# A change to a kernel

A Trainium2 kernel in raw Bass. Each change is traced through the code before it is run; then its result is given, and at the end why.

## The inputs

From the reference program:

~~~python
D_MODEL = 1024
BATCH = 1
SEQ = 1024
DEPTH = 1
DEC_BATCH = 1
DEC_SEQ = 32
PAST_LEN = 512
CHUNK = 64
N_HEADS = 16
N_KV_HEADS = 4
HEAD_DIM = 64
GROUP = N_HEADS // N_KV_HEADS
ROT_DIM = HEAD_DIM // 4
ROPE_THETA = 500000.0
WINDOW = 128
WIN_CHUNKS = WINDOW // CHUNK
ATTN_SCALE = HEAD_DIM ** -0.5
LRU_WIDTH = D_MODEL
LRU_BLOCKS = 16
LRU_BLOCK_DIM = LRU_WIDTH // LRU_BLOCKS
LRU_C = 8.0
CONV_W = 4
D_FF = -(-8 * D_MODEL // (3 * 256)) * 256
Q_W = N_HEADS * HEAD_DIM
KV_W = N_KV_HEADS * HEAD_DIM
N_IN = Q_W + 2 * KV_W + 2 * LRU_WIDTH + 2 * D_MODEL
IN_SPLITS = (Q_W, Q_W + KV_W, Q_W + 2 * KV_W, Q_W + 2 * KV_W + LRU_WIDTH, Q_W + 2 * KV_W + 2 * LRU_WIDTH)
RMS_EPS = 1e-6
NEG_INF = -1e30
kernel_name = "hybrid_swa_sink_rglru_streaming_step"
_drawn_inputs = setup_inputs
def setup_inputs(seed: int = 0) -> dict:
    key = jax.random.key(seed)
    ks = jax.random.split(key, 26)
    f32 = jnp.float32
    nrm = lambda k, shape, s: jax.random.normal(k, shape, f32) * s
    u = jax.random.uniform(ks[16], (DEPTH, LRU_WIDTH), f32, minval=0.9, maxval=0.999)
    base = u ** (1.0 / LRU_C)
    lru_lambda = jnp.log(base) - jnp.log1p(-base)
    return {
        "x_prompt": nrm(ks[0], (BATCH, SEQ, D_MODEL), 1.0),
        "x_sample": nrm(ks[1], (DEC_BATCH, DEC_SEQ, D_MODEL), 1.0),
        "cache_k": nrm(ks[2], (DEPTH, DEC_BATCH, WINDOW, N_KV_HEADS, HEAD_DIM), 1.0),
        "cache_v": nrm(ks[3], (DEPTH, DEC_BATCH, WINDOW, N_KV_HEADS, HEAD_DIM), 1.0),
        "state_conv": nrm(ks[4], (DEPTH, DEC_BATCH, CONV_W - 1, LRU_WIDTH), 1.0),
        "state_lru": nrm(ks[5], (DEPTH, DEC_BATCH, LRU_WIDTH), 0.5),
        "attn_norm": 1.0 + nrm(ks[6], (DEPTH, D_MODEL), 0.05),
        "w_in": nrm(ks[7], (DEPTH, D_MODEL, N_IN), D_MODEL ** -0.5),
        "q_norm": 1.0 + nrm(ks[8], (DEPTH, HEAD_DIM), 0.05),
        "k_norm": 1.0 + nrm(ks[9], (DEPTH, HEAD_DIM), 0.05),
        "sinks": nrm(ks[10], (DEPTH, N_HEADS), 0.5),
        "conv_w": nrm(ks[11], (DEPTH, CONV_W, LRU_WIDTH), CONV_W ** -0.5),
        "conv_b": nrm(ks[12], (DEPTH, LRU_WIDTH), 0.01),
        "w_rg": nrm(ks[13], (DEPTH, LRU_BLOCKS, LRU_BLOCK_DIM, LRU_BLOCK_DIM), LRU_BLOCK_DIM ** -0.5),
        "b_rg": nrm(ks[14], (DEPTH, LRU_WIDTH), 0.01),
        "w_ig": nrm(ks[15], (DEPTH, LRU_BLOCKS, LRU_BLOCK_DIM, LRU_BLOCK_DIM), LRU_BLOCK_DIM ** -0.5),
        "b_ig": nrm(ks[17], (DEPTH, LRU_WIDTH), 0.01),
        "lru_lambda": lru_lambda,
        "w_attn_out": nrm(ks[18], (DEPTH, Q_W, D_MODEL), Q_W ** -0.5),
        "w_lru_out": nrm(ks[19], (DEPTH, LRU_WIDTH, D_MODEL), LRU_WIDTH ** -0.5),
        "w_o": nrm(ks[20], (DEPTH, D_MODEL, D_MODEL), D_MODEL ** -0.5),
        "ffn_norm": 1.0 + nrm(ks[21], (DEPTH, D_MODEL), 0.05),
        "w_gate_up": nrm(ks[22], (DEPTH, D_MODEL, 2 * D_FF), D_MODEL ** -0.5),
        "w_down": nrm(ks[23], (DEPTH, D_FF, D_MODEL), D_FF ** -0.5),
    }
def setup_inputs(seed=0):
    import zlib
    import numpy as np
    out = dict(_drawn_inputs(seed))
    spreads = {}
    factors = {'q_norm': 8.0, 'sinks': 64.0, 'b_rg': 23.002, 'b_ig': 8.0}
    for name, (base, spread) in spreads.items():
        noise = np.random.default_rng([zlib.crc32(name.encode()), seed]).standard_normal(out[name].shape)
        drawn = base * np.exp(spread * noise) if base else spread * noise
        out[name] = __import__('jax').numpy.asarray(drawn.astype(out[name].dtype))
    for name, factor in factors.items():
        out[name] = (out[name] * factor).astype(out[name].dtype)
    return out
~~~

## The kernel

This version passes the check below. Parts that the changes do not touch are left out, as marked.

~~~python
import math
from contextlib import ExitStack
import numpy as np
import concourse.bass as bass
from concourse import mybir
D = 1024
SEQ, DEC = 1024, 32
T = SEQ + DEC
PAST = 512
CHUNK, WINDOW, HD, KVH = 64, 128, 64, 4
ROT, THETA = HD // 4, 500000.0
FF = 2816
EPS = 1e-6
P = 128
KC = D // P
NB = 3
BW = T // NB
CONV = 4
XPW = T + 2 * (CONV - 1)
SX0, SX1 = SEQ + CONV - 1, SEQ + 2 * (CONV - 1)
GROUPS = KVH
FFI = FF // P // 2
UW = 1024
KV_CACHED = CHUNK
# ... lines 25 to 31 stand in the diff
C_GAIN = C_VEC + KC * NV_IN
C_SINK = C_GAIN + 2
C_END = C_SINK + D // P
HT = 32
def unit_shape(u):
    if u == AU - 1:
        return DEC, KV_CACHED + DEC, SEQ
    return CHUNK, min(u + 1, 2) * CHUNK, u * CHUNK
class Count:
    def __init__(self):
        self.at, self.reg = 0, None
    def add(self, n=1):
        self.at += n
    def enter(self, reg, first, per):
        self.entry, self.first, self.per, self.reg = self.at, first, per, reg
        self.at -= per * first
    def leave(self, trips):
        assert self.at == self.entry - self.per * self.first + self.per, "the loop's body advances by `per`"
        self.at, self.reg = self.entry + self.per * trips, None
    def value(self, plus=0):
        return self.at + plus if self.reg is None else self.reg * self.per + (self.at + plus)
class Job:
    def __init__(self, bank, before, after, unit, done):
        self.bank, self.before, self.after, self.unit, self.done = bank, before, after, unit, done
class Plan:
# ... lines 57 to 66 stand in the diff
        else:
            done = (self.job_done, self.jobs.value(1))
        job = Job(b, u.value(), u.value(1), self.units.value(), done)
        u.add()
# ... lines 71 to 88 stand in the diff
    ALU, ACT, AX = mybir.AluOpType, mybir.ActivationFunctionType, mybir.AxisListType
    kt_dram = nc.dram_tensor("kt_scratch", [KVH * HD, KW], f32, kind="Internal").ap()
    v_dram = nc.dram_tensor("v_scratch", [T, KVH * HD], f32, kind="Internal").ap()
    mb_dram = nc.dram_tensor("mb_scratch", [KC, P, T], f32, kind="Internal").ap()
    ta_dram = nc.dram_tensor("ta_scratch", [KC, P, T], f32, kind="Internal").ap()
    def blk(n):
        return slice(n * BW, (n + 1) * BW)
    ctx = ExitStack()
    with ctx:
        def tensor(stack, name, shape, dt=f32):
            return stack.enter_context(nc.sbuf_tensor(name, shape, dt))
        def sem(name):
            return ctx.enter_context(nc.semaphore(name))
# ... lines 102 to 105 left out
        wh = tensor(ctx, "wh", [P, 2, UW], f32r)
        wl = tensor(ctx, "wl", [P, 2, UW], f32r)
        acc = tensor(ctx, "acc", [P, KC, T])
        acth = tensor(ctx, "acth", [P, KC, T], f32r)
        actl = tensor(ctx, "actl", [P, KC, T], f32r)
# ... lines 111 to 121 left out
        with ExitStack() as s:
# ... lines 123 to 131 left out
            pl = tensor(s, "pl", [P, 2, T], f32r)
            tail = tensor(s, "tail", [P, KC, 8])
            vst = tensor(s, "vst", [P, 2, KVH * HD])
        with ExitStack() as s:
# ... lines 136 to 144 stand in the diff
            rt1 = tensor(s, "rt1", [P, BW])
            rt2 = tensor(s, "rt2", [P, BW])
            kst = tensor(s, "kst", [P, 2, BW])
            tg = tensor(s, "tg", [P, 3, BW])
            pr = tensor(s, "pr", [P, 3, 2, P])
            pt = tensor(s, "pt", [P, 2, 2 * P])
            o32 = tensor(s, "o32", [P, 2, 2, CHUNK])
            snk = tensor(s, "snk", [P, 2, 2])
            sm = tensor(s, "sm", [P, 3, 6, 2])
# ... lines 154 to 162 left out
        with ExitStack() as s:
            sg = tensor(s, "sg", [P, NB, BW])
            tu = tensor(s, "tu", [P, 2, BW])
        hh = acth[:, 0:4, :].rearrange("p (s c) t -> p s c t", s=2)
# ... lines 167 to 172 stand in the diff
        free = [sem(f"bank_free{i}") for i in range(6)]
        vec_done, sp_act = sem("vectors_done"), sem("softplus_exp")
        xsq_done, xss_done, xstd_done, xrec_done = sem("x_squared"), sem("x_sumsq"), sem("x_std"), sem("x_rstd")
        x32_done, xh_done, xl_done, zero_done = sem("x_normed"), sem("x_high"), sem("x_low"), sem("acc_zeroed")
        vg_done, pad_done, conv_done, tail_done = sem("lru_vectors"), sem("conv_pads"), sem("conv_taps"), sem("tails")
        xch_done, xcl_done, a_done, tau_done = sem("conv_high"), sem("conv_low"), sem("lru_a"), sem("lru_tau")
        ix_done, aa_done, msq_done, mult_done = sem("lru_gated_x"), sem("lru_a_squared"), sem("lru_mult_squared"), sem("lru_mult")
        one_done, b_done, h_done, prod_done = sem("lru_first_mult"), sem("lru_b"), sem("lru_h"), sem("lru_product")
        ph_done, pl_done = sem("product_high"), sem("product_low")
        v_stored, kv_stored, cs_loaded = [sem(f"v_stored{i}") for i in range(2)], sem("kv_stored"), sem("rope_loaded")
        ss_done, rot_done, std_done = sem("qk_sumsq"), sem("qk_rotated"), sem("qk_std")
        rot_used, t1_done, rsum_done, rrec_done, rh_done, rope_done = (
            sem("rope_sin"), sem("rope_cos"), sem("rope_sum"), sem("qk_rstd"), sem("rope_head0"), sem("rope_done"))
        k_stored = [sem(f"k_stored{i}") for i in range(2)]
        gb_done, mb_stored = sem("lru_gated"), [sem(f"mb_stored{i}") for i in range(2)]
        kvg_loaded = sem("kv_group_loaded")
        snk_done = sem("sinks_done")
        s_done, t_done, o_done = sem("scores_done"), sem("probs_transposed"), sem("attended")
        mx_done, nm0_done, nm_done = sem("row_max"), sem("neg_max"), sem("sink_less_max")
        exp_done, den_done, rc_done, p_done = sem("exp_done"), sem("denominator"), sem("denominator_inverse"), sem("probs_done")
        pt_done, o32_done, oh_done, ol_done = sem("probs_t_copied"), sem("o_copied"), sem("o_high"), sem("o_low")
        ta_stored = [sem(f"ta_stored{i}") for i in range(NB)]
        mg_loaded = [sem(f"merge_loaded{i}") for i in range(5)]
        mg1_done, mg2_done, mh_done, ml_done = sem("merge_a"), sem("merged"), sem("merged_high"), sem("merged_low")
        xr_loaded = [sem(f"x_again{n}") for n in range(NB)]
        x1_done, n2h_done, x1sq_done, n2l_done, ssum_done = sem("x1_done"), sem("n2_high"), sem("x1_squared"), sem("n2_low"), sem("x1_sumsq")
        ssall_done, std2_done, rstd2_done = sem("x1_sumsq_all"), sem("x1_std"), sem("x1_rstd")
# ... lines 200 to 203 left out
        def wait(eng, s, value):
            if isinstance(value, int):
                if value > 0:
                    eng.wait_ge(s, value)
            else:
                v = eng.to_reg(value) if eng is nc.gpsimd else eng.snap(value)
                eng.wait_ge(small_in_s, 16)
                eng.wait_ge(s, v)
        @block.gpsimd
        def _(pool):
# ... lines 214 to 227 left out
        def _(pe):
            plan = Plan(job_done, unit_done)
            def mm(*args, **kw):
                return nc.tensor.matmul(*args, **kw)
            def weights(slot_check=0):
                wait(pe, split_done, 2 * plan.units.value(1 + slot_check))
# ... lines 234 to 237 left out
            def dense(slot, rh, rl, before=None, each=None):
                weights()
                for n in range(NB):
                    job = plan.take(last=n == NB - 1)
                    if before:
                        before(n)
                    wait(pe, free[job.bank], job.before)
                    out = bank[job.bank][:, 0:BW]
                    for k in range(KC):
                        w = slice(k * P, (k + 1) * P)
                        i1 = mm(out, wh[:, slot, w], rh[:, k, blk(n)], start=k == 0, stop=False)
                        if each:
                            each()
                        i2 = mm(out, wh[:, slot, w], rl[:, k, blk(n)], start=False, stop=False)
                        if each:
                            each()
                        i3 = mm(out, wl[:, slot, w], rh[:, k, blk(n)], start=False, stop=k == KC - 1)
                        if k == KC - 1:
                            i3.then_inc(job.done[0], 1)
                        if each:
                            each()
            def down(rh, rl, after_first=None):
                for half in range(2):
                    weights()
                    for ml in range(4):
                        for n in range(NB):
                            job = plan.take(last=ml == 3 and n == NB - 1)
                            wait(pe, free[job.bank], job.before)
                            out = bank[job.bank][:, 0:BW]
                            for k in range(2):
                                w = slice(k * 512 + ml * P, k * 512 + (ml + 1) * P)
                                mm(out, wh[:, half, w], rh[:, k, blk(n)], start=k == 0, stop=False)
                                mm(out, wh[:, half, w], rl[:, k, blk(n)], start=False, stop=False)
                                i3 = mm(out, wl[:, half, w], rh[:, k, blk(n)], start=False, stop=k == 1)
                            i3.then_inc(job.done[0], 1)
                        if half == 0 and ml == 0 and after_first:
                            after_first()
# ... lines 275 to 309 left out
            for t in range(9):
# ... lines 311 to 313 left out
                wait(pe, free[job.bank], job.before)
                out, c0 = bank[job.bank][:, 0:KVH * HD], min(t * P, T - P)
                for k in range(KC):
                    w, x = slice(k % 4 * 256, k % 4 * 256 + 256), slice(c0, c0 + P)
                    mm(out, acth[:, k, x], wh[:, k // 4, w], start=k == 0, stop=False)
                    mm(out, acth[:, k, x], wl[:, k // 4, w], start=False, stop=False)
                    i = mm(out, actl[:, k, x], wh[:, k // 4, w], start=False, stop=k == KC - 1)
                    if t == 8 and k == 3:
# ... lines 322 to 329 stand in the diff
                mm(aux1[:, 0:BW], perm, qsb[:, k % 2, :], start=True, stop=True).then_inc(rot_done, 1)
            def qk(base, late=None):
                for i in range(2):
                    weights()
                    for n in range(NB):
                        job = plan.take(last=n == NB - 1)
                        wait(pe, free[job.bank], job.before)
                        out = bank[job.bank][:, 0:BW]
                        for k in range(KC):
                            w = slice(k * P, (k + 1) * P)
                            mm(out, wh[:, i, w], acth[:, k, blk(n)], start=k == 0, stop=False)
                            mm(out, wh[:, i, w], actl[:, k, blk(n)], start=False, stop=False)
                            i3 = mm(out, wl[:, i, w], acth[:, k, blk(n)], start=False, stop=k == KC - 1)
# ... lines 343 to 412 stand in the diff
                for slot in range(2):
                    dense(slot, acth, actl)
            plan.end(KC // 2)
            def sumsq2():
                for n in range(NB):
                    if n == 2:
                        pe.wait_ge(std2_done, 1)
                    mm((aux0, aux1)[n % 2][:, 0:BW], ones, ssum[:, blk(n)], start=True, stop=True).then_inc(ssall_done, 1)
# ... lines 421 to 440 left out
        def _(act):
# ... lines 442 to 462 left out
            def lru_front(g, first):
# ... lines 464 to 487 left out
                for i in range(2):
                    wait(act, xcl_done, 2 * g + i + 1)
                    for gate in range(2):
                        for n in range(NB):
                            job = plan.take(last=gate == 1 and n == NB - 1)
                            wait(act, *job.done)
                            dst = (xp, ti)[gate][:, i, blk(n)]
# ... lines 495 to 511 left out
            def skip_down():
                for k in range(2 * 4 * NB):
                    plan.take(last=k % (4 * NB) == 4 * NB - 1)
# ... lines 515 to 559 left out
            def qk_root(base, k):
                wait(act, ss_done, base + k + 1)
                wait(act, rope_done, base + k - 1)
                f(qstd[:, k % 2, :], aux0[:, 0:BW], ACT.Sqrt, scale=1.0 / HD, bias=EPS).then_inc(std_done, 1)
            def store_k(k):
                act.wait_ge(rope_done, k + 1)
                n, slot, rows = k % NB, k % 2, slice(k // NB * P, (k // NB + 1) * P)
# ... lines 567 to 581 left out
            for k in range(6):
# ... lines 583 to 585 left out
                else:
                    qk_root(6, k - 1)
                if k < 2:
                    store_k(4 + k)
            def load_group(g):
# ... lines 591 to 597 stand in the diff
                                 (vgr[0:KV_CACHED, AU - 1, :], vc_in[WINDOW - KV_CACHED:WINDOW, cols]),
                                 (vgr[KV_CACHED:KV_CACHED + DEC, AU - 1, :], v_dram[SEQ:T, cols])):
                    act.dma_start(dst, src).then_inc(kvg_loaded, 16)
# ... lines 601 to 623 stand in the diff
                    wait(act, t_done, n0 + i - 1)
                    if i >= 3:
                        wait(act, o_done, n0 + i - 3)
# ... lines 627 to 632 stand in the diff
                    q, k, _ = unit_shape(i)
                    r = i % 3
                    wait(act, nm_done, n0 + i + 1)
# ... lines 636 to 663 stand in the diff
                    for k in range(6):
# ... lines 665 to 677 stand in the diff
                act.dma_start(mg[:, m % 5, 1, :], mb_dram[m]).then_inc(mg_loaded[m % 5], 16)
            for n in range(NB):
                act.wait_ge(ta_stored[n], 16 * KC)
            for i in range(2):
                act.wait_ge(mb_stored[i], 16 * KC // 2)
            act.wait_ge(ol_done, AU * GROUPS)
# ... lines 684 to 731 left out
        def _(dve):
            plan = Plan(job_done, unit_done)
            V = nc.vector
            stt = V.scalar_tensor_tensor
# ... lines 736 to 775 left out
            def skip(jobs, per_unit=NB):
                for n in range(jobs):
                    plan.take(last=n % per_unit == per_unit - 1)
            def add_down(half, ms=range(4)):
                for ml in ms:
                    for n in range(NB):
                        job = plan.take(last=ml == 3 and n == NB - 1)
                        wait(dve, *job.done)
                        a = acc[:, 4 * half + ml, blk(n)]
                        V.tensor_tensor(a, bank[job.bank][:, 0:BW], a, ALU.add).then_inc(free[job.bank], 1)
                return job
# ... lines 787 to 851 left out
            jobs = [None, None]
# ... lines 853 to 872 left out
            def rope(base, k):
# ... lines 874 to 881 left out
                wait(dve, std_done, base + k + 1)
                V.reciprocal(qstd[:, k % 2, :], qstd[:, k % 2, :]).then_inc(rrec_done, 1)
                wait(dve, rsum_done, base + k + 1)
                wait(dve, rrec_done, base + k + 1)
            def rope_k(k):
                rope(0, k)
                if k >= 2:
                    dve.wait_ge(k_stored[k % 2], 16 * {2: 1, 3: 1, 4: 5, 5: 2}[k])
                V.tensor_tensor(kst[:, k % 2, :], rt1[:, :], qstd[:, k % 2, :], ALU.mult).then_inc(rope_done, 1)
# ... lines 891 to 950 stand in the diff
                    wait(dve, exp_done, n0 + i)
                    V.tensor_tensor(sm[rows, r, 5, :], sm[rows, r, 3, :], sm[rows, r, 4, :], ALU.add).then_inc(den_done, 1)
                    wait(dve, den_done, n0 + i)
                    V.reciprocal(sm[rows, r, 5, :], sm[rows, r, 5, :]).then_inc(rc_done, 1)
                    wait(dve, rc_done, n0 + i)
                    V.tensor_tensor(pr[rows, r, :, 0:k], pr[rows, r, :, 0:k],
                                    sm[rows, r, 5, :].rearrange("p (h k) -> p h k", k=1).to_broadcast([2 * q, 2, k]),
                                    ALU.mult).then_inc(p_done, 1)
                if 0 <= i - 4 < AU:
                    q, _, q0 = unit_shape(i - 4)
# ... lines 961 to 985 stand in the diff
                    .then_inc(ml_done, 1)
            for m in range(KC):
                job = add_down(m // 4, [m % 4])
                dve.wait_ge(free[job.bank], job.after)
                dve.wait_ge(mg_loaded[m % 5], 32 * (m // 5 + 1))
                stt(mg[:, m % 5, 0, :], mg[:, m % 5, 0, :], 1.0, acc[:, m, :], ALU.add, ALU.mult).then_inc(mg1_done, 1)
# ... lines 992 to 1056 left out
            for m in range(KC):
                start = plan.bank
                add_down(m // 4, [m % 4])
                last = (start + NB - 1) % 6
                final_jobs.append((last, plan.uses[last].value()))
        @block.sync
        def _(sp):
# ... lines 1064 to 1073 left out
            for m in range(KC):
                b, uses = final_jobs[m]
# ... lines 1076 to 1085 left out
def weight_units(w):
    w_in, wao, wlo, wo = w["w_in"][0], w["w_attn_out"][0], w["w_lru_out"][0], w["w_o"][0]
    wgu, wd, wr, wi = w["w_gate_up"][0], w["w_down"][0], w["w_rg"][0], w["w_ig"][0]
    q0, k0, v0, x0, y0, a0 = 0, D, D + KVH * HD, D + 2 * KVH * HD, 2 * D + 2 * KVH * HD, 3 * D + 2 * KVH * HD
    b0 = a0 + D
    def cols(m, c0):
        return m[:, c0:c0 + P].reshape(KC, P, P).transpose(1, 0, 2).reshape(P, UW)
    def rows(m, pair):
        part = m[pair * 2 * P:(pair + 1) * 2 * P].reshape(2, P, 2, 512)
        return [part[:, :, h].transpose(1, 0, 2).reshape(P, UW) for h in range(2)]
# ... lines 1096 to 1109 left out
    units = front(0)
    for g in range(1, GROUPS):
        units += front(g) + rows(wlo, g - 1)
    units += [w_in[h * 512:(h + 1) * 512, v0:v0 + KVH * HD].reshape(4, P, KVH * HD).transpose(1, 0, 2).reshape(P, UW)
              for h in range(2)]
    units += rows(wlo, GROUPS - 1)
# ... lines 1116 to 1125 stand in the diff
        units += hidden(i) + rows(wd, i - 1)
    units += rows(wd, FFI - 1)
    return np.stack(units)
def by_feature(a):
    a = np.moveaxis(a, -1, 0)
    return np.moveaxis(a.reshape((KC, P) + a.shape[1:]), 0, 1)
def rope_tables():
# ... lines 1133 to 1137 left out
    return np.stack([np.tile(cos, (2, 1)), np.tile(sin, (2, 1))], 1)
def constants():
    blk, perm = np.zeros((P, P), np.float32), np.zeros((P, P), np.float32)
# ... lines 1141 to 1147 left out
def kernel(**inputs):
    import concourse.bacc as _bacc
    from concourse.bass_utils import run_bass_kernel_spmd as _run
    a = {k: np.asarray(v) for k, v in inputs.items()}
# ... lines 1152 to 1159 stand in the diff
        "small": small,
        "x": np.ascontiguousarray(by_feature(x)),
        "rope": rope_tables(),
        "weights": weight_units(a),
# ... lines 1164 to 1169 left out
    args = [nc.dram_tensor(f"in_{k}", v.shape, mybir.dt.float32, kind="ExternalInput").ap() for k, v in arrays.items()]
    args += [nc.dram_tensor(f"out_{k}", s, mybir.dt.float32, kind="ExternalOutput").ap() for k, s in outs.items()]
# ... lines 1172 to 1180 left out
~~~

## The check

Each version is built for the chip and then run in the instruction-level simulator with its race detector on. The run must end, and the outputs must be finite and agree with the reference within bounds. A version can fail by a data race, a semaphore race, a deadlock, NaN or inf, wrong values, a read of memory that it has not written, or a refusal by the build. The simulator fills memory that was never written with NaN and refuses most reads of bytes that still belong to an earlier tile. The race detector takes semaphore waits and drains, with what follows from them, as order. Queue order serves between TensorE's matmuls and transposes, except in the row-tile case below; on another engine it does not order a compute instruction's write after an earlier compute instruction's read, whatever the distance. It also counts as data races, when nothing orders them, two engines on one PSUM bank and 32-partition quadrant, reads included; two matmuls from different row tiles of one tiling mode into one bank and quadrant; and two Pool instructions in which different Q7 cores both read or both write the same 16 partitions, the cores being counted from each operand's start partition. A wait on an engine's compute instruction covers its earlier compute instructions. Most reads of SBUF or PSUM bytes last written under another tensor's name are refused, padding included.

## Change 1, to the kernel above

~~~diff
--- before.py
+++ after.py
@@ -25,7 +25,9 @@
 KW = SEQ + KV_CACHED + DEC
 AU = SEQ // CHUNK + 1
 ASLOTS = AU + 3
-SLOT_MM = 7
+SIDE_MM = 4 * 3 * KC * NB
+START_MM, SLOT_MM = 28, 13
+RING_A = 4
 (V_G1, V_G2, V_W0, V_W1, V_W2, V_W3, V_CB, V_BR, V_BI, V_LAM, V_S0, V_S1, V_S2, V_H0, V_SP, V_NSP) = range(16)
 NV_IN, NV = 14, 16
 C_ID, C_ONE, C_BLK, C_PERM, C_VEC = 0, P, 2 * P, 3 * P, 4 * P
@@ -57,10 +59,12 @@
     def __init__(self, job_done, unit_done):
         self.job_done, self.unit_done = job_done, unit_done
         self.uses = [Count() for _ in range(6)]
-        self.jobs, self.units, self.bank = Count(), Count(), 0
+        self.jobs, self.units, self.bank, self.banks = Count(), Count(), 0, 6
+    def ring(self, banks):
+        self.bank, self.banks = 0, banks
     def take(self, last=False):
         b = self.bank
-        self.bank = (b + 1) % 6
+        self.bank = (b + 1) % self.banks
         u = self.uses[b]
         if last:
             done = (self.unit_done, self.units.value(1))
@@ -71,18 +75,22 @@
         (self.units if last else self.jobs).add()
         return job
     def loop(self, reg, first, jobs, units):
-        for u in self.uses:
-            u.enter(reg, first, jobs // 6)
+        for u in self.uses[:self.banks]:
+            u.enter(reg, first, jobs // self.banks)
         self.jobs.enter(reg, first, jobs - units)
         self.units.enter(reg, first, units)
     def end(self, trips):
-        for c in [*self.uses, self.jobs, self.units]:
+        for c in [*self.uses[:self.banks], self.jobs, self.units]:
             c.leave(trips)
+def side_down(plan, k):
+    return plan.take(last=k in (KC * NB - 5, KC * NB - 1))
+def steps_before(mm):
+    return min(max((mm - START_MM) // SLOT_MM + 1, 0), ASLOTS)
 L_FRONT = 6
 N_UNITS = GROUPS * (L_FRONT + 2) + 2 + 2 + 2 + KC + (GROUPS - 1) * 6 + 4 + KC + FFI * 6
 JOBS_L = 4 * NB + 4 * NB + KC * NB
-JOBS_A = 2 * NB + 2 * NB + KC * NB
-KVG_DMAS = 16 * 6
+JOBS_A = KC * NB + 2 * NB + 2 * NB
+KVG_DMAS = 16 * 7
 JOBS_F = 2 * (4 * NB + KC * NB)
 def build(nc, small_in, x_in, cs_in, w_in, kc_in, vc_in, y_out, kp_out, vp_out, ks_out, vs_out, tail_out):
     f32, f32r = mybir.dt.float32, mybir.dt.float32r
@@ -136,9 +144,9 @@
             oh = tensor(s, "oh", [P, 2, T], f32r)
             ol = tensor(s, "ol", [P, 2, T], f32r)
             cs = tensor(s, "cs", [P, 2, T])
-            kg = tensor(s, "kg", [HD, KW])
+            kg = tensor(s, "kg", [P, KW])
             vgr = tensor(s, "vgr", [P, AU, HD])
-            qt = tensor(s, "qt", [HD, 2, 2 * T])
+            qt = tensor(s, "qt", [P, 2 * T])
             qsb = tensor(s, "qsb", [P, 2, BW])
             qsq = tensor(s, "qsq", [P, 2, BW])
             qstd = tensor(s, "qstd", [P, 2, BW])
@@ -167,6 +175,7 @@
         hl = actl[:, 0:4, :].rearrange("p (s c) t -> p s c t", s=2)
         bank = [ctx.enter_context(nc.psum_tensor(f"bank{i}", [P, 512], f32)) for i in range(8)]
         aux0, aux1 = bank[6], bank[7]
+        sbank = bank[RING_A:RING_A + 2]
         small_in_s, x_in_s = sem("small_loaded"), [sem(f"x_loaded{n}") for n in range(NB)]
         raw_loaded = [sem(f"weights_loaded{i}") for i in range(2)]
         split_done, unit_done, job_done = sem("weights_split"), sem("unit_done"), sem("job_done")
@@ -322,8 +331,8 @@
                         i.then_inc(unit_done, 1)
                 i.then_inc(job.done[0], 1)
             lru_down(GROUPS - 1)
-            def qk_aux(base, k, job):
-                wait(pe, free[job.bank], job.after)
+            def qk_aux(base, k, b, after):
+                wait(pe, free[b], after)
                 wait(pe, std_done, base + k)
                 mm(aux0[:, 0:BW], blkones, qsq[:, k % 2, :], start=True, stop=True).then_inc(ss_done, 1)
                 wait(pe, rot_used, base + k)
@@ -343,70 +352,101 @@
                         i3.then_inc(job.done[0], 1)
                         if late:
                             qk_aux(*late)
-                        late = (base, NB * i + n, job)
+                        late = (base, NB * i + n, job.bank, job.after)
                 return late
             late = qk(0)
             late = qk(6, late)
-            for m in range(KC):
+            for m in range(KC - 2):
                 dense(m % 2, acth, actl)
                 if m == 0:
                     qk_aux(*late)
-            def values(u):
-                q, k, _ = unit_shape(u)
-                mm(aux0[0:HD, 256:256 + 4 * q], vgr[0:k, u, :], pt[0:k, u % 2, 0:4 * q],
-                   start=True, stop=True).then_inc(o_done, 1)
             def attention_step(g, i):
                 n0 = g * AU
                 if 0 <= i - 2 < AU:
                     q, k, _ = unit_shape(i - 2)
                     wait(pe, p_done, n0 + i - 1)
-                    wait(pe, pt_done, n0 + i - 2)
+                    if i >= 3:
+                        wait(pe, pt_done, n0 + i - 2)
                     for h in range(2):
                         x = nc.tensor.transpose(aux1[0:k, h * 2 * q:(h + 1) * 2 * q], pr[0:2 * q, (i - 2) % 3, h, 0:k],
                                                 ident[0:2 * q, 0:2 * q])
                     x.then_inc(t_done, 1)
-                if i < AU or i >= 3:
-                    wait(pe, exp_done, n0 + min(i, AU))
-                    wait(pe, o32_done, n0 + max(i - 3, 0))
-                if 0 <= i - 3 < AU:
-                    wait(pe, pt_done, n0 + i - 2)
-                if i == AU - 1:
-                    values(i - 3)
                 if i < AU:
                     q, k, q0 = unit_shape(i)
                     k0 = q0 + q - k if i < AU - 1 else SEQ
+                    if i >= 2:
+                        wait(pe, exp_done, n0 + i - 1)
                     for h in range(2):
-                        x = mm(aux0[0:2 * q, h * P:h * P + k], qt[:, h, 2 * q0:2 * (q0 + q)], kg[:, k0:k0 + k],
-                               start=True, stop=True)
+                        rows = slice(h * HD, (h + 1) * HD)
+                        x = mm(sbank[i % 2][0:2 * q, h * P:h * P + k], qt[rows, 2 * q0:2 * (q0 + q)],
+                               kg[rows, k0:k0 + k], start=True, stop=True)
                     x.then_inc(s_done, 1)
-                if 0 <= i - 3 < AU and i != AU - 1:
-                    values(i - 3)
-            def group(g, last):
-                wait(pe, rope_done, 6 * g + 12)
-                wait(pe, kvg_loaded, KVG_DMAS * (g + 1))
+                if 0 <= i - 3 < AU:
+                    q, k, _ = unit_shape(i - 3)
+                    wait(pe, pt_done, n0 + i - 2)
+                    if i >= 4:
+                        wait(pe, o32_done, n0 + i - 3)
+                    for h in range(2):
+                        x = mm(aux0[h * HD:(h + 1) * HD, 0:2 * q], vgr[0:k, i - 3, :],
+                               pt[0:k, (i - 3) % 2, h * 2 * q:(h + 1) * 2 * q], start=True, stop=True)
+                    x.then_inc(o_done, 1)
+            def down_blocks(rh, rl, each):
+                weights(1)
+                for n in range(NB):
+                    for m in range(KC):
+                        job = side_down(plan, n * KC + m)
+                        wait(pe, free[job.bank], job.before)
+                        out = bank[job.bank][:, 0:BW]
+                        for k in range(2):
+                            w = slice(k * 512 + m % 4 * P, k * 512 + (m % 4 + 1) * P)
+                            mm(out, wh[:, m // 4, w], rh[:, k, blk(n)], start=k == 0, stop=False)
+                            each()
+                            mm(out, wh[:, m // 4, w], rl[:, k, blk(n)], start=False, stop=False)
+                            each()
+                            i3 = mm(out, wl[:, m // 4, w], rh[:, k, blk(n)], start=False, stop=k == 1)
+                            if k == 1:
+                                i3.then_inc(job.done[0], 1)
+                            each()
+            def group(g, first, last):
                 done = [0, 0]
+                b = (plan.bank - 1) % RING_A
+                late = (6 * g + 6, 5, b, plan.uses[b].value())
                 def each():
                     done[0] += 1
-                    if done[0] % SLOT_MM == 0 and done[1] < ASLOTS:
+                    if done[0] == START_MM // 2 and not first:
+                        qk_aux(*late)
+                    if steps_before(done[0]) > done[1]:
+                        if done[1] == 0:
+                            wait(pe, rope_done, 6 * g + 12)
+                            wait(pe, kvg_loaded, KVG_DMAS * (g + 1))
                         attention_step(g, done[1])
                         done[1] += 1
+                if first:
+                    for i in range(2):
+                        dense(i, acth, actl, None, each)
+                else:
+                    wait(pe, ol_done, AU * g)
+                    down_blocks(oh, ol, each)
                 for i in range(2):
                     dense(i, acth, actl, None, each)
-                assert done[1] == ASLOTS
+                assert done[1] == ASLOTS and done[0] == SIDE_MM
                 if last:
+                    plan.ring(6)
                     wait(pe, ol_done, AU * (g + 1))
                     down(oh, ol)
                 else:
                     wait(pe, pt_done, AU * (g + 1))
                     wait(pe, o32_done, AU * (g + 1))
-                    late = qk(6 * g + 12)
-                    wait(pe, ol_done, AU * (g + 1))
-                    down(oh, ol, lambda: qk_aux(*late))
-            with pe.Fori(0, GROUPS - 1) as g:
-                plan.loop(g, 0, JOBS_A, 6)
-                group(g, False)
-            plan.end(GROUPS - 1)
-            group(GROUPS - 1, True)
+                    qk(6 * g + 12)
+            for b in (RING_A, RING_A + 1):
+                pe.wait_ge(free[b], plan.uses[b].value())
+            plan.ring(RING_A)
+            group(0, True, False)
+            with pe.Fori(1, GROUPS - 1) as g:
+                plan.loop(g, 1, JOBS_A, 6)
+                group(g, False, False)
+            plan.end(GROUPS - 2)
+            group(GROUPS - 1, False, True)
             pe.wait_ge(ml_done, KC)
             with pe.Fori(0, KC // 2) as i:
                 plan.loop(i, 0, 2 * NB, 2)
@@ -591,7 +631,8 @@
                 cols = bass.ds(g * HD, HD)
                 lower = v_dram[0:SEQ - CHUNK, cols].rearrange("(u p) d -> p u d", p=CHUNK)
                 upper = v_dram[CHUNK:SEQ, cols].rearrange("(u p) d -> p u d", p=CHUNK)
-                for dst, src in ((kg[:, :], kt_dram[cols, :]),
+                for dst, src in ((kg[0:HD, :], kt_dram[cols, :]),
+                                 (kg[HD:P, :], kt_dram[cols, :]),
                                  (vgr[0:CHUNK, 1:AU - 1, :], lower),
                                  (vgr[CHUNK:P, 1:AU - 1, :], upper),
                                  (vgr[0:CHUNK, 0, :], v_dram[0:CHUNK, cols]),
@@ -601,23 +642,24 @@
             def store_mb(m):
                 act.wait_ge(gb_done, NB * (m + 1))
                 act.dma_start(mb_dram[m], acc[:, m, :]).then_inc(mb_stored[m // 4], 16)
-            for m in range(KC):
+            def gate_b(m, n):
+                job = plan.take(last=n == NB - 1)
+                act.wait_ge(*job.done)
+                wait(act, gb_done, NB * (m - 1) + n + 1)
+                f(tg[:, n, :], bank[job.bank][:, 0:BW], ACT.Tanh, scale=0.5).then_inc(free[job.bank], 1)
+                if m == 0 and n == 0:
+                    qk_root(6, 5)
+                if m >= 1 and n == 1:
+                    store_mb(m - 1)
+            for m in range(KC - 2):
                 for n in range(NB):
-                    job = plan.take(last=n == NB - 1)
-                    act.wait_ge(*job.done)
-                    wait(act, gb_done, NB * (m - 1) + n + 1)
-                    f(tg[:, n, :], bank[job.bank][:, 0:BW], ACT.Tanh, scale=0.5).then_inc(free[job.bank], 1)
-                    if m == 0 and n == 0:
-                        qk_root(6, 5)
-                    if m >= 1 and n == 1:
-                        store_mb(m - 1)
+                    gate_b(m, n)
                 if m == 0:
                     act.wait_ge(k_stored[0], 16 * 6)
                     act.wait_ge(k_stored[1], 16 * 6)
                     act.wait_ge(kv_stored, 16 * 3)
                     load_group(0)
-            store_mb(KC - 1)
-            def attention_step(g, i):
+            def attention_step(g, i, read):
                 n0 = g * AU
                 if 0 <= i - 2 < AU:
                     q, k, _ = unit_shape(i - 2)
@@ -627,6 +669,8 @@
                     f(pt[0:k, i % 2, 0:4 * q], aux1[0:k, 0:4 * q], ACT.Copy).then_inc(pt_done, 1)
                 if 0 <= i - 4 < AU:
                     q, _, q0 = unit_shape(i - 4)
+                    if i - 4 in read:
+                        wait(act, *read[i - 4])
                     wait(act, o32_done, n0 + i - 3)
                     f(oh[:, :, q0:q0 + q], o32[:, i % 2, :, 0:q], ACT.Copy).then_inc(oh_done, 1)
                 if i < AU:
@@ -636,28 +680,40 @@
                     if i >= 3:
                         wait(act, t_done, n0 + i - 2)
                     for h in range(2):
-                        f(pr[0:2 * q, r, h, 0:k], aux0[0:2 * q, h * P:h * P + k], ACT.Exp, scale=HD ** -0.5,
+                        f(pr[0:2 * q, r, h, 0:k], sbank[i % 2][0:2 * q, h * P:h * P + k], ACT.Exp, scale=HD ** -0.5,
                           bias=sm[0:2 * q, r, 1, h:h + 1], accum_out=sm[0:2 * q, r, 3, h:h + 1])
                     f(sm[0:2 * q, r, 4, :], sm[0:2 * q, r, 2, :], ACT.Exp).then_inc(exp_done, 1)
-            def group(g, last):
-                jobs = []
+            def group(g, first, last):
+                jobs, read = [], {}
+                if not first:
+                    qk_root(6 * g + 6, 5)
+                    down = [side_down(plan, k) for k in range(KC * NB)]
+                    for n in range(NB):
+                        read[max(-(-n * BW // CHUNK) - (n > 0), 0)] = down[(n + 1) * KC - 1].done
                 def store_ta(j):
                     wait(act, free[jobs[j].bank], jobs[j].after)
                     act.dma_start(ta_dram[2 * g + j // NB, :, blk(j % NB)], tg[:, j % NB, :])\
                         .then_inc(ta_stored[j % NB], 16)
+                def gate_a(j):
+                    job = plan.take(last=j % NB == NB - 1)
+                    jobs.append(job)
+                    wait(act, *job.done)
+                    if j >= NB:
+                        wait(act, ta_stored[j % NB], 32 * g + 16)
+                    elif first:
+                        wait(act, gb_done, NB * (KC - 1) + j + 1)
+                    f(tg[:, j % NB, :], bank[job.bank][:, 0:BW], ACT.Tanh, scale=0.5).then_inc(free[job.bank], 1)
+                    if j == 0 and first:
+                        store_mb(KC - 1)
+                    if j >= 1:
+                        store_ta(j - 1)
+                side = [lambda j=j: gate_b(KC - 2 + j // NB, j % NB) for j in range(2 * NB)] if first else []
+                side += [lambda j=j: gate_a(j) for j in range(2 * NB)]
                 for i in range(ASLOTS + 2):
-                    attention_step(g, i)
-                    if i > (len(jobs) + 1) * NB * KC // SLOT_MM and len(jobs) < 2 * NB:
-                        j = len(jobs)
-                        job = plan.take(last=j % NB == NB - 1)
-                        jobs.append(job)
-                        wait(act, *job.done)
-                        if not (isinstance(g, int) and g == 0 and j < NB):
-                            wait(act, ta_stored[j % NB], 32 * g + 16 * (j // NB))
-                        f(tg[:, j % NB, :], bank[job.bank][:, 0:BW], ACT.Tanh, scale=0.5).then_inc(free[job.bank], 1)
-                        if j >= 1:
-                            store_ta(j - 1)
-                assert len(jobs) == 2 * NB
+                    attention_step(g, i, read)
+                    while side and steps_before(SIDE_MM - (len(side) - 1) * 3 * KC) <= i:
+                        side.pop(0)()
+                assert not side
                 store_ta(2 * NB - 1)
                 if not last:
                     load_group(g + 1)
@@ -665,13 +721,16 @@
                         qk_copy(6 * g + 12, k, qgain)
                         if k >= 1:
                             qk_root(6 * g + 12, k - 1)
-                    qk_root(6 * g + 12, 5)
-                    skip_down()
-            with act.Fori(0, GROUPS - 1) as g:
-                plan.loop(g, 0, JOBS_A, 6)
-                group(g, False)
-            plan.end(GROUPS - 1)
-            group(GROUPS - 1, True)
+                    for n in range(NB):
+                        wait(act, ta_stored[n], 32 * g + 32)
+            plan.ring(RING_A)
+            group(0, True, False)
+            with act.Fori(1, GROUPS - 1) as g:
+                plan.loop(g, 1, JOBS_A, 6)
+                group(g, False, False)
+            plan.end(GROUPS - 2)
+            group(GROUPS - 1, False, True)
+            plan.ring(6)
             skip_down()
             def load_merge(m):
                 act.dma_start(mg[:, m % 5, 0, :], ta_dram[m]).then_inc(mg_loaded[m % 5], 16)
@@ -891,60 +950,46 @@
             def rope_q(base, k):
                 rope(base, k)
                 n = k % NB
-                dst = qt[:, k // NB, 2 * n * BW:2 * (n + 1) * BW].rearrange("p (b h t) -> p b h t", h=2, t=HT)
-                for h in range(2):
-                    rows = slice(h * HD, (h + 1) * HD)
-                    V.tensor_tensor(dst[:, :, h, :], rt1[rows, :].rearrange("p (b t) -> p b t", t=HT),
-                                    qstd[rows, k % 2, :].rearrange("p (b t) -> p b t", t=HT),
-                                    ALU.mult).then_inc((rh_done, rope_done)[h], 1)
+                dst = qt[:, 2 * n * BW:2 * (n + 1) * BW].rearrange("p (b i t) -> p b i t", i=2, t=HT)
+                V.tensor_tensor(dst[:, :, k // NB, :], rt1[:, :].rearrange("p (b t) -> p b t", t=HT),
+                                qstd[:, k % 2, :].rearrange("p (b t) -> p b t", t=HT), ALU.mult).then_inc(rope_done, 1)
             dve.wait_ge(cs_loaded, 16)
             skip(4 * NB)
             for k in range(6):
                 rope_k(k)
             for k in range(5):
                 rope_q(6, k)
-            for m in range(KC):
+            def gated(m, n):
+                job = plan.take(last=n == NB - 1)
+                dve.wait_ge(free[job.bank], job.after)
+                stt(acc[:, m, blk(n)], tg[:, n, :], 1.0, acc[:, m, blk(n)], ALU.add, ALU.mult).then_inc(gb_done, 1)
+            for m in range(KC - 2):
                 for n in range(NB):
-                    job = plan.take(last=n == NB - 1)
-                    dve.wait_ge(free[job.bank], job.after)
-                    stt(acc[:, m, blk(n)], tg[:, n, :], 1.0, acc[:, m, blk(n)], ALU.add, ALU.mult).then_inc(gb_done, 1)
+                    gated(m, n)
                 if m == 0:
                     rope_q(6, 5)
-                if m == KC - 2:
-                    dve.wait_ge(mb_stored[0], 16 * 4)
-                    V.memset(acc[:, 0:4, :], 0.0).then_inc(zero_done, 1)
-            dve.wait_ge(mb_stored[1], 16 * 4)
-            V.memset(acc[:, 4:8, :], 0.0).then_inc(zero_done, 1)
-            dve.wait_ge(zero_done, 3)
             def attention_step(g, i):
                 n0 = g * AU
-                if 0 <= i - 3 < AU:
-                    q, _, _ = unit_shape(i - 3)
-                    if i < AU:
-                        wait(dve, s_done, n0 + i + 1)
-                    wait(dve, o_done, n0 + i - 2)
-                    if i >= 5:
-                        wait(dve, oh_done, n0 + i - 4)
-                        wait(dve, ol_done, n0 + i - 4)
-                    o = aux0[0:HD, 256:256 + 4 * q].rearrange("p (x h t) -> p x h t", h=2, t=HT)
-                    def dst(rows):
-                        if q == HT:
-                            return o32[rows, (i + 1) % 2, :, 0:HT]
-                        return o32[rows, (i + 1) % 2, :, :].rearrange("p i (b t) -> p (i b) t", t=HT)
-                    V.tensor_copy(dst(slice(0, HD)), o[:, :, 0, :])
-                    V.tensor_copy(dst(slice(HD, P)), o[:, :, 1, :]).then_inc(o32_done, 1)
                 if i < AU:
                     q, k, _ = unit_shape(i)
                     r = i % 3
                     rows = slice(0, 2 * q)
                     wait(dve, s_done, n0 + i + 1)
-                    V.tensor_reduce(sm[rows, r, 0, :], aux0[rows, 0:256].rearrange("p (h k) -> p h k", h=2)[:, :, 0:k],
+                    V.tensor_reduce(sm[rows, r, 0, :], sbank[i % 2][rows, 0:256].rearrange("p (h k) -> p h k", h=2)[:, :, 0:k],
                                     AX.X, ALU.max).then_inc(mx_done, 1)
                     wait(dve, mx_done, n0 + i + 1)
                     stt(sm[rows, r, 1, :], sm[rows, r, 0, :], -HD ** -0.5, snk[rows, 0, :], ALU.mult, ALU.min)\
                         .then_inc(nm0_done, 1)
                     wait(dve, nm0_done, n0 + i + 1)
                     V.tensor_tensor(sm[rows, r, 2, :], sm[rows, r, 1, :], snk[rows, 1, :], ALU.add).then_inc(nm_done, 1)
+                if 0 <= i - 3 < AU:
+                    q, _, _ = unit_shape(i - 3)
+                    wait(dve, o_done, n0 + i - 2)
+                    if i >= 5:
+                        wait(dve, oh_done, n0 + i - 4)
+                        wait(dve, ol_done, n0 + i - 4)
+                    V.tensor_copy(o32[:, (i + 1) % 2, :, 0:q].rearrange("p i (b t) -> p b i t", t=HT),
+                                  aux0[:, 0:2 * q].rearrange("p (b i t) -> p b i t", i=2, t=HT)).then_inc(o32_done, 1)
                 if 0 <= i - 1 < AU:
                     q, k, _ = unit_shape(i - 1)
                     r, rows = (i - 1) % 3, slice(0, 2 * q)
@@ -961,25 +1006,43 @@
                     wait(dve, oh_done, n0 + i - 3)
                     V.tensor_tensor(ol[:, :, q0:q0 + q], o32[:, i % 2, :, 0:q], oh[:, :, q0:q0 + q].bitcast(f32),
                                     ALU.subtract).then_inc(ol_done, 1)
-            def group(g):
+            def group(g, first, last):
+                if not first:
+                    rope_q(6 * g + 6, 5)
                 V.tensor_copy(snk[:, 0, :], nsink[:, bass.ds(2 * g, 2)]).then_inc(snk_done, 1)
                 V.tensor_copy(snk[:, 1, :], sink[:, bass.ds(2 * g, 2)]).then_inc(snk_done, 1)
                 wait(dve, snk_done, 2 * g + 2)
+                if first:
+                    side = [(3 * KC * (j + 1), lambda j=j: gated(KC - 2 + j // NB, j % NB)) for j in range(2 * NB)]
+                else:
+                    side = [(6 * (k + 1), lambda k=k: add_down_block(k)) for k in range(KC * NB)]
                 for i in range(ASLOTS + 2):
                     attention_step(g, i)
+                    while side and steps_before(side[0][0]) <= i:
+                        side.pop(0)[1]()
                 skip(2 * NB)
-            with dve.Fori(0, GROUPS - 1) as g:
-                plan.loop(g, 0, JOBS_A, 6)
-                group(g)
-                skip(2 * NB)
-                for k in range(5):
-                    rope_q(6 * g + 12, k)
-                add_down(0, [0])
-                rope_q(6 * g + 12, 5)
-                add_down(0, [1, 2, 3])
-                add_down(1)
-            plan.end(GROUPS - 1)
-            group(GROUPS - 1)
+                if first:
+                    for half in range(2):
+                        dve.wait_ge(mb_stored[half], 16 * 4)
+                        V.memset(acc[:, 4 * half:4 * half + 4, :], 0.0).then_inc(zero_done, 1)
+                    dve.wait_ge(zero_done, 3)
+                if not last:
+                    skip(2 * NB)
+                    for k in range(5):
+                        rope_q(6 * g + 12, k)
+            def add_down_block(k):
+                job = side_down(plan, k)
+                wait(dve, *job.done)
+                a = acc[:, k % KC, blk(k // KC)]
+                V.tensor_tensor(a, bank[job.bank][:, 0:BW], a, ALU.add).then_inc(free[job.bank], 1)
+            plan.ring(RING_A)
+            group(0, True, False)
+            with dve.Fori(1, GROUPS - 1) as g:
+                plan.loop(g, 1, JOBS_A, 6)
+                group(g, False, False)
+            plan.end(GROUPS - 2)
+            group(GROUPS - 1, False, True)
+            plan.ring(6)
             def merge_low(m):
                 dve.wait_ge(mh_done, m + 1)
                 V.tensor_tensor(actl[:, m, :], mg[:, m % 5, 0, :], acth[:, m, :].bitcast(f32), ALU.subtract)\
@@ -1116,10 +1179,12 @@
     units += [cols(w_in, k0 + i * P) for i in range(2)] + queries(0)
     units += [cols(w_in, b0 + m * P) for m in range(KC)]
     for g in range(GROUPS):
+        if g:
+            units += rows(wao, g - 1)
         units += [cols(w_in, a0 + (2 * g + i) * P) for i in range(2)]
         if g < GROUPS - 1:
             units += queries(g + 1)
-        units += rows(wao, g)
+    units += rows(wao, GROUPS - 1)
     units += [cols(wo, m * P) for m in range(KC)]
     units += hidden(0)
     for i in range(1, FFI):
@@ -1152,8 +1217,7 @@
     x = np.concatenate([a["x_prompt"][0], a["x_sample"][0]], 0)
     vectors = np.stack([a["attn_norm"][0], a["ffn_norm"][0], *a["conv_w"][0], a["conv_b"][0], a["b_rg"][0], a["b_ig"][0],
                         a["lru_lambda"][0], *a["state_conv"][0, 0], a["state_lru"][0, 0]])
-    pairs = a["sinks"][0].reshape(8, 2).T
-    sinks = np.tile(np.repeat(pairs, HT, 0), (2, 1))
+    sinks = np.tile(np.repeat(a["sinks"][0].reshape(GROUPS, 2, 2).transpose(1, 0, 2).reshape(2, 8), HT, 0), (2, 1))
     gains = np.stack([np.tile(a["q_norm"][0], 2), np.tile(a["k_norm"][0], 2)], 1)
     small = np.concatenate(constants() + [by_feature(vectors).reshape(P, KC * NV_IN), gains, sinks], 1)
     arrays = {
~~~

### Trace

1. Hunks in order.
   - Constants: `START_MM, SLOT_MM = 28, 13`, `RING_A = 4`, `SIDE_MM` = 4·3·8·3 = 288.
   - `Plan`: `ring(banks)`, with `take`, `loop` and `end` over `self.banks`; `side_down`, `steps_before`; `JOBS_A` = 24+6+6 = 36; `KVG_DMAS` = 16·7.
   - Tensors: `kg` [128, KW] holding K twice, `qt` [128, 2T], `sbank` = banks 4 and 5.
   - PE: `qk_aux` takes bank and count; last two b-gate units move into group 0; scores go to `sbank[i % 2]` from partition halves; values go to `aux0` halves; `down_blocks`; new `group`; loop 1..2 with groups 0 and 3 peeled.
   - ACT: seven group loads, `gate_b`, `gate_a`, `read`, peeled groups.
   - DVE: full-partition `rope_q`, `gated`, one `o32` copy, `add_down_block` interleaved with the steps.
   - Host: weight unit order and sink layout.

2. Ring arithmetic. Group 0 takes 4·3 = 12 side jobs and 6 query jobs, 18 on four banks, so the next group starts at bank 2. Each looped group takes 24+6+6 = 36 jobs, nine per bank, matching `jobs // self.banks`, and 36 % 4 = 0 restores the bank. Units: 2 from `side_down` (k = 19 and 23), 2 gates, 2 query units = 6, as `plan.loop(g, 1, JOBS_A, 6)` says. The three shown engines call `ring(RING_A)` and `ring(6)` at matching jobs. Before the switch PE waits `free[b]` for banks 4 and 5, so the gate readers of those banks are done.

3. Does the slot count fill? `steps_before(288)` = min(260//13 + 1, 20) = 20 = `ASLOTS`. Group 0 issues 4·72 = 288 matmuls; a later group 24·6 + 2·72 = 288. The assert holds.

4. `kg` and `qt` writers. `(kg[0:HD, :], kt_dram[cols, :])` and `(kg[HD:P, :], ...)` fill both halves; the loads now number seven, and PE waits `KVG_DMAS * (g + 1)`. `rope_q` writes all 128 partitions of `qt`, one 32-token slot per query pair, for k = 0..5. With i = k // NB, the pairs interleave at stride 32, covering 2T columns. Partition half h holds that head of the pair. The sink row pattern [GROUPS, i, h] transposed to i-major agrees with rows i and column h. No unwritten bytes.

5. Score matmuls, new operand placement. Group 0, step 0: q = 64, k = 64, q0 = 0, k0 = 0.
   - h = 0: output `sbank[0][0:128, 0:64]`, operands `qt[0:64, 0:128]`, `kg[0:64, 0:64]`.
   - h = 1: output `sbank[0][0:128, 128:192]`, operands `qt[64:128, 0:128]`, `kg[64:128, 0:64]`.

   Before the change both heads read the 64 partitions of a [HD, ...] tensor, so both stood on one row tile. Now the contraction of h = 1 starts at partition 64, and the Trainium skill's TensorE page takes the tile row from the operands' start partition. The pair therefore runs on row tiles 0 and 64, the same 64-row mode, with different row groups.

6. Does anything order the pair? The loop body holds only `x = mm(...)`; `s_done` is attached after the loop to h = 1. The only wait, `wait(pe, exp_done, n0 + i - 1)`, stands before h = 0 and starts at i = 2. Queue order does not serve across row tiles. The Trainium skill's PSUM page says two TensorE writes from different row tiles into one bank and quadrant raise a collision, and that software must synchronize them. Disjoint columns (0:64 against 128:192) do not help, since both lie in bank 4, partitions 0 to 127, all four quadrants. Middle step i = 8: the same in bank 4, columns 0:128 and 128:256. Last unit i = 16: q = 32, output partitions 0:64, still the same two quadrants. This is a PSUM data race at every step, beginning with group 0, step 0.

7. Value matmuls: do they have the same trouble? Both heads contract over `vgr[0:k, ...]` and `pt[0:k, ...]` from partition 0, one row tile. Outputs are `aux0[0:64]` and `aux0[64:128]`, separate quadrants. The pair is clean, and `o32_done` orders the copies against the next write.

8. `sbank` readers: DVE's reduce waits `s_done`; ACT's Exp waits `nm_done`, which follows `mx_done`; PE reuses a bank two steps later, after `exp_done` ≥ n0+i-1. No second-engine conflict there.

9. Does DVE's interleaving progress in a later group? Each down job has 2·3 = 6 matmuls. PE jobs 0..3 fill the four ring banks by matmul 24. Job 4 starts before matmul 25 with `wait(pe, free[job.bank], job.before)`, needing job 0 drained. PE issues step 0 only at matmul 28: `steps_before(27)` = -1+1 = 0 and `steps_before(28)` = 1. DVE runs `attention_step(g, 0)` first, whose `wait(dve, s_done, n0 + i + 1)` needs PE's step 0, and only then pops `add_down_block(0)`, since `steps_before(6)` clamps to 0.

10. Hence in group 1 PE stands at matmul 25 on job 0's bank, while DVE stands on the scores of step 0. Could another line free that bank? `add_down_block` carries the only increment of `free` for these jobs, and DVE runs it after the step. Nothing else breaks the circle: a deadlock, reached with g = 1. The earlier `qk_aux` at matmul 14 and `rope_q(6 * g + 6, 5)` do complete, so they are not the block.

11. Group 0 avoids that circle. Its side jobs have 24 matmuls; step 0 falls inside job 1, well before any fifth job, and DVE's `gated` calls come after steps already issued. The first group's attention therefore runs, including the unordered score pair.

12. Other places briefly. `store_mb(KC - 1)` follows `gb_done` ≥ 24 in `gate_a(0)`; the memsets of `acc` wait `mb_stored`. ACT's write of `oh` at a `read` index waits for the down jobs that read that block, including the next group's overlap. These close.

13. Ranking. The row-tile pair of step 6 is met on every schedule at the first score step of group 0. The deadlock of step 10 is also certain but needs group 1, later in time, and a loop body with register counts gives the build no evident view of it. The forecast is a data race on `sbank[0]` between the two score matmuls; if that pair were not counted, the run would hang.

Verdict before the run: it fails with a data race (chance of passing: 2 in 100).

### Result

The version failed with a data race.

~~~text
PsumBankConflict: PSUM bank conflict (core 0): PE WRITE(bank4) and the earlier PE WRITE(bank4) both use PSUM bank 4, partitions 0-31, and nothing orders them: the earlier instruction is PE instruction #2885 and engine PE is only synchronized with PE instructions through #2832. PSUM collision: two Tensor Engine matmuls from different row tiles (stationary operands at SBUF partitions 0 and 64, tiling mode 64x128) write the same PSUM bank quadrant (partitions 0-127 and 0-127) without ordering. The PE array runs different row tiles of one tiling mode concurrently; on trn2 this is NRT error 1004 (PSUM_COLLISION) at 4 or more fp32 columns per matmul and silently wrong sums at 1-2 columns.
Prior Instruction I-2377 :  PE Matmult wait:S[kv_group_loaded]>=112 out=[dt.float32@bank4_set:[[512, 128], [1, 64]]] in=[dt.float32@kg_set:[[1120, 64], [1, 64]], dt.float32@qt_set:[[2112, 64], [1, 128]]] start_tensor_calc=True stop_tensor_calc=True tile_size=(64, 128) tile_position=(0, 0) 
Current Instruction I-2378 :  PE Matmult out=[dt.float32@bank4_set+128:[[512, 128], [1, 64]]] in=[dt.float32@kg_set+71680:[[1120, 64], [1, 64]], dt.float32@qt_set+135168:[[2112, 64], [1, 128]]] start_tensor_calc=True stop_tensor_calc=True tile_size=(64, 128) tile_position=(64, 0)  update:S[scores_done]++1
~~~

## Trying a fix

Steps 5 and 6 hold: I-2377 and I-2378 are heads 0 and 1 of group 0, step 0, row tiles 0 and 64, both in bank4; only I-2378 updates `scores_done`. A completion wait can separate them. Steps 9 and 10's `START_MM` deadlock needs mending too.

~~~diff
--- before.py
+++ after.py
@@ -27,5 +27,5 @@
 ASLOTS = AU + 3
 SIDE_MM = 4 * 3 * KC * NB
-START_MM, SLOT_MM = 28, 13
+START_MM, SLOT_MM = 24, 13
 RING_A = 4
 (V_G1, V_G2, V_W0, V_W1, V_W2, V_W3, V_CB, V_BR, V_BI, V_LAM, V_S0, V_S1, V_S2, V_H0, V_SP, V_NSP) = range(16)
@@ -198,4 +198,5 @@
         snk_done = sem("sinks_done")
         s_done, t_done, o_done = sem("scores_done"), sem("probs_transposed"), sem("attended")
+        s0_done = sem("scores_head0")
         mx_done, nm0_done, nm_done = sem("row_max"), sem("neg_max"), sem("sink_less_max")
         exp_done, den_done, rc_done, p_done = sem("exp_done"), sem("denominator"), sem("denominator_inverse"), sem("probs_done")
@@ -381,4 +382,7 @@
                         x = mm(sbank[i % 2][0:2 * q, h * P:h * P + k], qt[rows, 2 * q0:2 * (q0 + q)],
                                kg[rows, k0:k0 + k], start=True, stop=True)
+                        if h == 0:
+                            x.then_inc(s0_done, 1)
+                            wait(pe, s0_done, n0 + i + 1)
                     x.then_inc(s_done, 1)
                 if 0 <= i - 3 < AU:
~~~

Head 1 now starts only after head 0 has completed, while `sbank[i % 2]` still alternates. With `START_MM` 24, step 0 is issued before down job 4 waits for its bank, and later steps come at most 13 matmuls after a job, inside the 18 that the ring allows. `steps_before(288)` still reaches 20. The main risks are one extra semaphore, more register waits on PE, and left-out lines whose order no printed line confirms. Chance of passing: 77 in 100.

The patched version passed the check.

The pass confirms that the wait on `s0_done` orders the score pair, a cure rather than a quieted check; no chip run was made. It gives up the overlap of the two heads' score matmuls, while `sbank[i % 2]` and the partition halves stay. `START_MM` 24 opens the circle of steps 9 and 10 by the printed arithmetic, but no run tested either hunk alone, nor showed the hang with 28.

## Why change 1 failed

The deciding rule is in the check's text and the PSUM page of the Trainium skill: queue order does not serve across row tiles of one tiling mode that write one bank and quadrant, and disjoint columns of one bank and quadrant still collide. Before the change both heads stood on partitions 0 to 63, one row tile, so queue order was enough.

The second fault's rule: a ring job's bank must be freed by work that does not itself wait for something PE issues only after its wait to reuse that bank, be it in the reusing job or later. With four banks and six matmuls a job, job 0's bank is needed right after matmul 24, so step 0, which DVE runs before freeing it, has to be issued by then.

The race is real on a chip too: the page reports measured error 1004 at four or more columns, and these matmuls write at least 64.

The trace in hindsight. The forecast was right; steps 5 and 6 decided it.

Step 6 is false in "a PSUM data race at every step": only the slots with `i < AU`, 17 of 20, issue scores; slots 17 to 19 issue none.

The deadlock of steps 9 and 10 stands in the printed lines but was not run by itself. The patched version lacks it: `steps_before(24)` is now 1, so PE issues step 0 right after matmul 24, before job 4's wait. For job 1 and later the old start already sufficed: job 1 ends at 12 and its bank is needed after matmul 30, past step 0 at 28.

Step 10's remark that `rope_q` completes rests partly on left-out lines of `rope`.

To carry over. When a change splits matmul operands over partition halves, check whether the resulting row tiles of one tiling mode write the same PSUM bank and quadrant, since neither TensorE queue order nor disjoint columns separates them.
